# A change to a kernel

A Trainium2 kernel in Tile. Each change is traced through the code before it is run; then its result is given, and at the end why.

## The inputs

From the reference program:

~~~python
D_MODEL = 2048
BATCH = 1
SEQ = 512
DEPTH = 1
CHUNK = 64
N_MIXERS = 2
EPS = 1e-6
SSM_EXPAND = 2
D_INNER = SSM_EXPAND * D_MODEL
SSM_HEADDIM = 64
SSM_HEADS = D_INNER // SSM_HEADDIM
SSM_GROUPS = 8
SSM_HEADS_PER_GROUP = SSM_HEADS // SSM_GROUPS
SSM_STATE = 128
SSM_CONV = 4
SSD_CHUNK = CHUNK
CONV_DIM = D_INNER + 2 * SSM_GROUPS * SSM_STATE
SSM_IN = D_INNER + CONV_DIM + SSM_HEADS
DT_MIN = 1e-3
DT_MAX = 1e-1
POOL_EXPAND = 2
D_POOL = POOL_EXPAND * D_MODEL
POOL_WINDOWS = (2, 4, 8, 16)
POOL_GROUPS = len(POOL_WINDOWS)
POOL_GROUP_DIM = D_POOL // POOL_GROUPS
kernel_name = "hybrid_ssd_multiscale_pool_trunk"
_drawn_inputs = setup_inputs
def setup_inputs(seed: int = 0) -> dict:
    key = jax.random.key(seed)
    ks = jax.random.split(key, 20)
    n_a = (DEPTH + N_MIXERS - 1) // N_MIXERS
    n_b = DEPTH // N_MIXERS
    f32 = jnp.float32
    x = jax.random.normal(ks[0], (BATCH, SEQ, D_MODEL), f32)
    ln_g = 1.0 + 0.05 * jax.random.normal(ks[1], (DEPTH, D_MODEL), f32)
    final_g = 1.0 + 0.05 * jax.random.normal(ks[2], (D_MODEL,), f32)
    ssm_w_in = jax.random.normal(ks[3], (n_a, D_MODEL, SSM_IN), f32) * D_MODEL ** -0.5
    ssm_conv_w = jax.random.normal(ks[4], (n_a, SSM_CONV, CONV_DIM), f32) * SSM_CONV ** -0.5
    ssm_conv_b = 0.01 * jax.random.normal(ks[5], (n_a, CONV_DIM), f32)
    u_dt = jax.random.uniform(ks[6], (n_a, SSM_HEADS), f32)
    dt0 = jnp.exp(u_dt * (np.log(DT_MAX) - np.log(DT_MIN)) + np.log(DT_MIN))
    ssm_dt_bias = dt0 + jnp.log(-jnp.expm1(-dt0))
    ssm_a_log = jnp.log(jax.random.uniform(ks[7], (n_a, SSM_HEADS), f32, 1.0, 16.0))
    ssm_d = 1.0 + 0.1 * jax.random.normal(ks[8], (n_a, SSM_HEADS), f32)
    ssm_norm_g = 1.0 + 0.05 * jax.random.normal(ks[9], (n_a, D_INNER), f32)
    ssm_w_out = jax.random.normal(ks[10], (n_a, D_INNER, D_MODEL), f32) * D_INNER ** -0.5
    pool_w_in = jax.random.normal(ks[11], (n_b, D_MODEL, 2 * D_POOL), f32) * D_MODEL ** -0.5
    pool_w_group = jax.random.normal(ks[12], (n_b, POOL_GROUPS, POOL_GROUP_DIM, POOL_GROUP_DIM), f32) * POOL_GROUP_DIM ** -0.5
    pool_scale = 1.0 + 0.1 * jax.random.normal(ks[13], (n_b, D_POOL), f32)
    pool_w_out = jax.random.normal(ks[14], (n_b, D_POOL, D_MODEL), f32) * D_POOL ** -0.5
    return {"x": x, "ln_g": ln_g, "final_g": final_g,
            "ssm_w_in": ssm_w_in, "ssm_conv_w": ssm_conv_w, "ssm_conv_b": ssm_conv_b,
            "ssm_dt_bias": ssm_dt_bias, "ssm_a_log": ssm_a_log, "ssm_d": ssm_d,
            "ssm_norm_g": ssm_norm_g, "ssm_w_out": ssm_w_out,
            "pool_w_in": pool_w_in, "pool_w_group": pool_w_group,
            "pool_scale": pool_scale, "pool_w_out": pool_w_out}
def setup_inputs(seed=0):
    import zlib
    import numpy as np
    out = dict(_drawn_inputs(seed))
    spreads = {}
    factors = {'ssm_conv_b': 5.767}
    for name, (base, spread) in spreads.items():
        noise = np.random.default_rng([zlib.crc32(name.encode()), seed]).standard_normal(out[name].shape)
        drawn = base * np.exp(spread * noise) if base else spread * noise
        out[name] = __import__('jax').numpy.asarray(drawn.astype(out[name].dtype))
    for name, factor in factors.items():
        out[name] = (out[name] * factor).astype(out[name].dtype)
    return out
~~~

## The kernel

This version passes the check below.

~~~python
from contextlib import ExitStack
import numpy as np
import concourse.bass as bass
import concourse.tile as tile
from concourse import mybir
from concourse._compat import with_exitstack
from concourse.masks import make_identity
F32 = mybir.dt.float32
F32R = mybir.dt.float32r
AF = mybir.ActivationFunctionType
ALU = mybir.AluOpType
MANUAL = {mybir.EngineType.PE, mybir.EngineType.SP}
P = 128
L = 512
DM = 2048
KT = DM // P
DI = 4096
G = 8
H = 64
HD = 64
NC = L // P
UPG = 4
NU = G * UPG
EPS = 1e-6
@with_exitstack
def mamba_layer(ctx: ExitStack, tc: tile.TileContext, d: dict, out: bass.AP):
    nc = tc.nc
    V, S, T, Q = nc.vector, nc.scalar, nc.tensor, nc.gpsimd
    sl = slice(None)
    ctx.enter_context(tc.manual_schedule(engines=MANUAL))
    const = ctx.enter_context(tc.tile_pool(name="const", bufs=1))
    wp = ctx.enter_context(tc.tile_pool(name="wp", bufs=3))
    yp0 = ctx.enter_context(tc.tile_pool(name="yp0", bufs=2))
    dram = ctx.enter_context(tc.tile_pool(name="dram", bufs=1, space=bass.MemoryType.DRAM))
    def psum(name, bufs):
        return tc.tile_pool(name=name, bufs=bufs, space=bass.MemoryType.PSUM)
    ps_mm = ctx.enter_context(psum("ps_mm", 2))
    ph1 = ExitStack()
    sp = ph1.enter_context(tc.tile_pool(name="ssd", bufs=1))
    phx = ExitStack()
    xp = phx.enter_context(tc.tile_pool(name="xhat", bufs=1, side="right"))
    ps_tr = ph1.enter_context(psum("ps_tr", 2))
    ps_yd = ph1.enter_context(psum("ps_yd", 1))
    ps_yo = ph1.enter_context(psum("ps_yo", 1))
    ps_st = ph1.enter_context(psum("ps_st", 1))
    lng = const.tile([P, KT], F32, name="lng")
    S.dma_start(lng, d["lng"])
    one = const.tile([P, 1], F32, name="one")
    V.memset(one, 1.0)
    S.activation(one, one, AF.Identity)
    par = const.tile([P, 48 * 5 + 2 * NU], F32, name="par")
    convw = par[:, 0:192].rearrange("p (t k) -> p t k", k=4)
    convb = par[:, 192:240]
    dskip = par[:, 240:240 + NU]
    ng = par[:, 240 + NU:240 + 2 * NU]
    dab = const.tile([P, 2 * H], F32, name="dab")
    dtb, expa = dab[:, 0:H], dab[:, H:2 * H]
    def load_piece(src, shape, parts=1):
        raw = wp.tile(shape, F32, name="raw", bufs=2)
        n = shape[1] // parts
        for i in range(parts):
            nc.sync.dma_start(raw[:, i * n:(i + 1) * n, :], src[:, i * n:(i + 1) * n, :])
        return raw
    def split_piece(raw, shape, parts=1):
        hi = wp.tile(shape, F32R, name="hi")
        lo = wp.tile(shape, F32R, name="lo")
        n = shape[1] // parts
        for i in range(parts):
            c = slice(i * n, (i + 1) * n)
            S.copy(out=hi[:, c, :], in_=raw[:, c, :])
            V.tensor_tensor(out=lo[:, c, :], in0=raw[:, c, :], in1=hi[:, c, :], op=ALU.subtract)
        return hi, lo
    def rsqrt_small(dst, ssq, pool, n, width, tag, bufs=1):
        v = pool.tile([P, width], F32, name=f"{tag}_v", bufs=bufs)
        V.tensor_scalar(out=v, in0=ssq, scalar1=1.0 / n, scalar2=EPS, op0=ALU.mult, op1=ALU.add)
        r = pool.tile([P, width], F32, name=f"{tag}_r", bufs=bufs)
        S.activation(r, v, AF.Sqrt)
        V.reciprocal(r, r)
        t = pool.tile([P, width], F32, name=f"{tag}_t", bufs=bufs)
        V.tensor_tensor(out=t, in0=r, in1=r, op=ALU.mult)
        V.tensor_tensor(out=t, in0=t, in1=v, op=ALU.mult)
        V.tensor_scalar(out=t, in0=t, scalar1=-0.5, scalar2=1.5, op0=ALU.mult, op1=ALU.add)
        V.tensor_tensor(out=dst, in0=r, in1=t, op=ALU.mult)
    yscr = [dram.tile([P, UPG, L], F32, name=f"yscr{g}") for g in range(G)]
    cscr = dram.tile([H, L], F32, name="cscr")
    escr = dram.tile([H, 2 * P], F32, name="escr")
    seq = [("B", 0), ("C", 0)]
    for u in range(NU):
        if u % UPG == UPG - 1 and u + 1 < NU:
            seq += [("B", (u + 1) // UPG), ("C", (u + 1) // UPG)]
        seq += [("x", u), ("z", u)]
    tile_of = {"z": 0, "x": 32, "B": 64, "C": 72}
    at = {s: i for i, s in enumerate(seq)}
    WSH = [P, 8, P]
    OSH = [P, 2, L]
    NP = 2 * len(seq)
    pieces = {}
    def w_src(n):
        kind, i = seq[n // 2]
        return d["wi"][tile_of[kind] + i, :, (n % 2) * 8:(n % 2) * 8 + 8, :]
    def get_piece(n):
        if n in pieces:
            return
        if n < NP:
            pieces[n] = split_piece(load_piece(w_src(n), WSH), WSH)
        else:
            kb, s, k2 = (n - NP) // 8, (n - NP) // 2 % 4, n % 2
            if kb < G - 1:
                pieces[n] = split_piece(load_piece(d["wo"][kb, s, :, 2 * k2:2 * k2 + 2, :], OSH), OSH)
    xh = [xp.tile([P, L], F32R, name=f"xh{k}") for k in range(KT)]
    xl = [xp.tile([P, L], F32R, name=f"xl{k}") for k in range(KT)]
    xr2 = [sp.tile([P, L + 3], F32, name=f"xr{i}") for i in range(2)]
    xbuf = [("csb", 2, 0), ("csb", 2, 0), ("m", 1, 0), ("msh", 1, 0), ("msl", 1, 0)]
    def load_x(k2):
        name, bufs, _ = xbuf[k2 % 5]
        raw = sp.tile([P, 2, L], F32, name=name, bufs=bufs)
        n = 2 if k2 else 1
        for j in range(0, 2, n):
            nc.sync.dma_start(raw[:, j:j + n, :], d["xT"][:, 2 * k2 + j:2 * k2 + j + n, :])
        return raw
    def split_x(k2, raw):
        for j in range(2):
            k = 2 * k2 + j
            S.activation(xh[k], raw[:, j, :], AF.Identity, scale=lng[:, k:k + 1])
            V.scalar_tensor_tensor(out=xl[k], in0=raw[:, j, :], scalar=lng[:, k:k + 1],
                                   in1=xh[k].bitcast(F32), op0=ALU.mult, op1=ALU.subtract)
    sx = const.tile([P, L], F32, name="sx")
    def square_x(k2, raw):
        S.activation(raw, raw, AF.Square)
        for j in range(2):
            if k2 + j == 0:
                V.tensor_copy(out=sx, in_=raw[:, 0, :])
            else:
                V.tensor_tensor(out=sx, in0=sx, in1=raw[:, j, :], op=ALU.add)
    def mm_k(ps, w, k8, k):
        hi, lo = w
        T.matmul(ps, hi[:, k8, :], xh[k], start=k == 0, stop=False)
        T.matmul(ps, hi[:, k8, :], xl[k], start=False, stop=False)
        T.matmul(ps, lo[:, k8, :], xh[k], start=False, stop=k == KT - 1)
    ps_bc = ps_yd.tile([P, 2, L], F32, name="yd")
    w0, raws, xraw = {}, {}, {}
    def bc_raw(t, half):
        raws[t, half] = wp.tile(WSH, F32, name="raw", bufs=2)
        w0[t, half] = (wp.tile(WSH, F32R, name="hi"), wp.tile(WSH, F32R, name="lo"))
    def bc_load(t, half, c):
        nc.sync.dma_start(raws[t, half][:, c, :], w_src(2 * t + half)[:, c, :])
    def bc_split(t, half, c):
        raw, (hi, lo) = raws[t, half], w0[t, half]
        S.copy(out=hi[:, c, :], in_=raw[:, c, :])
        V.tensor_tensor(out=lo[:, c, :], in0=raw[:, c, :], in1=hi[:, c, :], op=ALU.subtract)
    q0, q1 = slice(0, 4), slice(4, 8)
    for t in range(2):
        bc_raw(t, 0)
    bc_load(0, 0, q0)
    xraw[0] = load_x(0)
    bc_load(1, 0, q0)
    xraw[1] = load_x(1)
    bc_load(0, 0, q1)
    bc_load(1, 0, q1)
    xraw[2] = load_x(2)
    for k in range(KT):
        if k == 0:
            bc_split(0, 0, q0)
            split_x(0, xraw[0])
            bc_split(1, 0, q0)
        elif k % 2 == 0:
            split_x(k // 2, xraw[k // 2])
        if k % 2 == 0:
            square_x(k // 2, xraw.pop(k // 2))
        if k == 2:
            for t in range(2):
                bc_split(t, 0, q1)
            xraw[3] = load_x(3)
        if k == 4:
            for t in range(2):
                bc_raw(t, 1)
                bc_load(t, 1, sl)
                if t == 0:
                    xraw[4] = load_x(4)
            xraw[5] = load_x(5)
        if k == 6:
            for t in range(2):
                bc_split(t, 1, q0)
            xraw[6] = load_x(6)
            xraw[7] = load_x(7)
        if k == 8:
            for t in range(2):
                bc_split(t, 1, q1)
        if k == 10:
            nc.sync.dma_start(par, d["par"])
            get_piece(4)
            nc.sync.dma_start(dab, d["dab"].partition_broadcast(P))
        if k == 12:
            get_piece(5)
        for t in range(2):
            mm_k(ps_bc[:, t, :], w0[t, k // 8], k % 8, k)
    ident = const.tile([P, P], F32, name="ident")
    make_identity(nc, ident)
    mask = const.tile([P, 3, P], F32, name="mask")
    Q.memset(mask, 1.0)
    for i in (0, 2):
        Q.affine_select(out=mask[:, i, :], in_=mask[:, i, :], compare_op=ALU.is_ge, fill=0.0, base=0,
                        pattern=[[1, P]], channel_multiplier=-1)
    tri = mask[:, 0, :]
    ones = const.tile([P, P], F32, name="ones")
    Q.memset(ones, 1.0)
    for x in xr2:
        Q.memset(x[:, 0:3], 0.0)
    rtok = const.tile([P, NC], F32, name="rtok")
    rbc = const.tile([P, L], F32, name="rbc")
    def x_norm():
        pssq = ps_tr.tile([P, L], F32, name="tr")
        for c in range(NC):
            T.matmul(pssq[:, c:c + 1], sx[:, c * P:(c + 1) * P], ones[:, 0:1], start=True, stop=True)
        rsqrt_small(rtok, pssq[:, 0:NC], const, DM, NC, "rx")
        diag = sp.tile([P, NC, P], F32, name="xs", bufs=2)
        for c in range(NC):
            V.tensor_scalar(out=diag[:, c, :], in0=ident, scalar1=rtok[:, c:c + 1], scalar2=None, op0=ALU.mult)
        def rest():
            prb = ps_tr.tile([P, L], F32, name="tr")
            for c in range(NC):
                T.matmul(prb[:, c * P:(c + 1) * P], ones, diag[:, c, :], start=True, stop=True)
            V.tensor_copy(out=rbc, in_=prb)
        return rest
    dt = const.tile([P, NC, H], F32, name="dt")
    cs = const.tile([P, NC, H], F32, name="cs")
    wl = const.tile([P, NC, H], F32, name="wl")
    win = const.tile([P, 2, H], F32, name="win")
    dts = {}
    def dt_load():
        wd = load_piece(d["wdt"], [P, KT, HD])
        wa = [sp.tile([P, KT // 2, P], F32R, name=n) for n in ("msh", "msl")]
        for i in range(2):
            c = slice(i * 8, i * 8 + 8)
            S.copy(out=wa[i][:, :, 0:H], in_=wd[:, c, :])
            V.tensor_tensor(out=wa[i][:, :, H:P], in0=wd[:, c, :], in1=wa[i][:, :, 0:H], op=ALU.subtract)
        dts["w"] = wa
    def dt_mm():
        ps = ps_tr.tile([P, L], F32, name="tr")
        for k in range(KT):
            w = dts["w"][k // 8][:, k % 8, :]
            T.matmul(ps, w, xh[k], start=k == 0, stop=False)
            T.matmul(ps, w, xl[k], start=False, stop=k == KT - 1)
        dr = sp.tile([P, L], F32, name="xs", bufs=2)
        V.tensor_tensor(out=dr, in0=ps, in1=rbc, op=ALU.mult)
        dts["r"] = dr
    def dt_softplus():
        pt = ps_tr.tile([P, NC, P], F32, name="tr")
        for c in range(NC):
            T.transpose(pt[:, c, :], dts["r"][:, c * P:(c + 1) * P], ident)
        t0 = sp.tile([P, NC, H], F32, name="z", bufs=2)
        t1 = sp.tile([P, NC, H], F32, name="y", bufs=2)
        t2 = sp.tile([P, NC, H], F32, name="z", bufs=2)
        V.tensor_tensor(out=t0, in0=pt[:, :, 0:H], in1=dtb.unsqueeze(1).to_broadcast([P, NC, H]), op=ALU.add)
        V.tensor_tensor(out=t0, in0=pt[:, :, H:P], in1=t0, op=ALU.add)
        V.scalar_tensor_tensor(out=t1, in0=t0, scalar=-1.0, in1=t0, op0=ALU.mult, op1=ALU.max)
        S.activation(t1, t1, AF.Exp, scale=-1.0)
        V.tensor_scalar(out=t2, in0=t1, scalar1=2.0, scalar2=None, op0=ALU.add)
        V.reciprocal(t2, t2)
        V.tensor_tensor(out=t1, in0=t1, in1=t2, op=ALU.mult)
        V.tensor_tensor(out=t2, in0=t1, in1=t1, op=ALU.mult)
        q = sp.tile([P, NC, H], F32, name="y", bufs=2)
        V.tensor_scalar(out=q, in0=t2, scalar1=1.0 / 17, scalar2=None, op0=ALU.mult)
        for n in (15, 13, 11, 9, 7, 5, 3):
            V.scalar_tensor_tensor(out=q, in0=q, scalar=1.0 / n, in1=t2, op0=ALU.add, op1=ALU.mult)
        V.scalar_tensor_tensor(out=q, in0=q, scalar=1.0, in1=t1, op0=ALU.add, op1=ALU.mult)
        V.tensor_scalar(out=t0, in0=t0, scalar1=0.0, scalar2=None, op0=ALU.max)
        V.scalar_tensor_tensor(out=dt, in0=q, scalar=2.0, in1=t0, op0=ALU.mult, op1=ALU.add)
        S.activation(expa, expa, AF.Exp)
        V.scalar_tensor_tensor(out=t1, in0=dt, scalar=-1.0, in1=expa.unsqueeze(1).to_broadcast([P, NC, H]),
                               op0=ALU.mult, op1=ALU.mult)
        dts["a"] = t1
    def dt_sums():
        pc = ps_tr.tile([P, NC, H], F32, name="tr")
        T.matmul(pc, tri, dts["a"], start=True, stop=True)
        V.tensor_copy(out=cs, in_=pc)
        pl = ps_tr.tile([P, NC, H], F32, name="tr")
        T.matmul(pl, ones, dts["a"], start=True, stop=True)
        V.tensor_tensor(out=wl, in0=pl, in1=cs, op=ALU.subtract)
        V.tensor_tensor(out=win[:, 0, :], in0=pl[:, 1, :], in1=wl[:, 0, :], op=ALU.add)
        V.tensor_copy(out=win[:, 1, :], in_=wl[:, 1, :])
        S.activation(win, win, AF.Exp)
    def dt_spread():
        pct = ps_tr.tile([H, NC, P], F32, name="tr")
        for c in range(NC):
            T.transpose(pct[:, c, :], cs[:, c, :], ident)
        cst = sp.tile([H, NC, P], F32, name="z", bufs=2)
        V.tensor_copy(out=cst, in_=pct)
        nc.sync.dma_start(cscr, cst.rearrange("h c l -> h (c l)"))
        ec = sp.tile([H, 2, P], F32, name="y", bufs=2)
        S.activation(ec[:, 0, :], cst[:, 2, :], AF.Exp)
        S.activation(ec[:, 1, :], cst[:, 3, :], AF.Exp, bias=cst[:, 2, P - 1:P])
        nc.sync.dma_start(escr, ec.rearrange("h c l -> h (c l)"))
    nconv = [0]
    def conv_silu(ps, t, name, bufs):
        xr = xr2[nconv[0] % 2]
        nconv[0] += 1
        V.tensor_tensor(out=xr[:, 3:L + 3], in0=ps, in1=rbc, op=ALU.mult)
        ca = sp.tile([P, L], F32, name=name, bufs=bufs)
        V.tensor_scalar(out=ca, in0=xr[:, 3:L + 3], scalar1=convw[:, t, 3:4], scalar2=convb[:, t:t + 1],
                        op0=ALU.mult, op1=ALU.add)
        for k in range(3):
            V.scalar_tensor_tensor(out=ca, in0=xr[:, k:k + L], scalar=convw[:, t, k:k + 1], in1=ca,
                                   op0=ALU.mult, op1=ALU.add)
        S.activation(ca, ca, AF.Silu)
        return ca
    def split(src, shape, name, bufs=1):
        hi = sp.tile(shape, F32R, name=name + "h", bufs=bufs)
        lo = sp.tile(shape, F32R, name=name + "l", bufs=bufs)
        S.copy(out=hi, in_=src)
        V.tensor_tensor(out=lo, in0=src, in1=hi, op=ALU.subtract)
        return hi, lo
    def mm3(o, a, b, sa, sb):
        T.matmul(o, a[0][sa], b[0][sb], start=True, stop=False)
        T.matmul(o, a[0][sa], b[1][sb], start=False, stop=False)
        T.matmul(o, a[1][sa], b[0][sb], start=False, stop=True)
    gr = [dict() for _ in range(G)]
    un = [dict() for _ in range(NU)]
    def g_b(g, ps):
        gr[g]["Bs"] = conv_silu(ps, 32 + g, "bc", 2)
        gr[g]["B"] = split(gr[g]["Bs"], [P, L], "bs")
    def g_bt(g):
        pbt = ps_tr.tile([P, 2, P], F32, name="tr")
        for c in range(2):
            T.transpose(pbt[:, c, :], gr[g]["Bs"][:, c * P:(c + 1) * P], ident)
        gr[g]["Bt"] = split(pbt, [P, 2, P], "bt", 2)
    def g_c(g, ps):
        gr[g]["C"] = split(conv_silu(ps, 40 + g, "bc", 2), [P, L], "cst", 2)
    def g_cb(g):
        cbm = sp.tile([P, 2, 3, P], F32, name="cbm")
        for i in range(2):
            pcb = ps_tr.tile([P, 3, P], F32, name="tr")
            s0 = slice(i * 2 * P, i * 2 * P + P)
            s1 = slice(i * 2 * P + P, (i + 1) * 2 * P)
            l2 = slice(i * 2 * P, (i + 1) * 2 * P)
            mm3(pcb[:, 0:2, :], gr[g]["B"], gr[g]["C"], (sl, s0), (sl, l2))
            mm3(pcb[:, 2, :], gr[g]["B"], gr[g]["C"], (sl, s1), (sl, s1))
            V.tensor_tensor(out=cbm[:, i], in0=pcb, in1=mask, op=ALU.mult)
        gr[g]["cbm"] = cbm
    def u_load(u):
        csb = sp.tile([P, 2, L], F32, name="csb", bufs=2)
        nc.sync.dma_start(csb, cscr[2 * u:2 * u + 2, :].partition_broadcast(P))
        ecs = sp.tile([P, 2 * P], F32, name="ecs", bufs=3)
        for hh in range(2):
            nc.sync.dma_start(ecs[hh * HD:hh * HD + HD, :], escr[2 * u + hh, :].partition_broadcast(HD))
        un[u]["csb"], un[u]["ecs"] = csb, ecs
    def u_decay(u):
        csb, h0, cbm = un[u]["csb"], 2 * u, gr[u // UPG]["cbm"]
        m = sp.tile([P, 2, 6 * P], F32, name="m")
        ma = m[:, :, 0:4 * P].rearrange("p c (h l) -> p c h l", h=2)
        mb = m[:, :, 4 * P:6 * P].rearrange("p c (h l) -> p c h l", h=2)
        for i in range(2):
            for hh in range(2):
                h = h0 + hh
                la = csb[:, hh, i * 2 * P:i * 2 * P + P]
                lb = csb[:, hh, i * 2 * P + P:(i + 1) * 2 * P]
                V.tensor_scalar(out=ma[:, i, hh, 0:P], in0=la, scalar1=cs[:, 2 * i, h:h + 1], scalar2=0.0,
                                op0=ALU.subtract, op1=ALU.min)
                V.tensor_scalar(out=ma[:, i, hh, P:2 * P], in0=lb, scalar1=wl[:, 2 * i, h:h + 1], scalar2=0.0,
                                op0=ALU.add, op1=ALU.min)
                V.tensor_scalar(out=mb[:, i, hh, :], in0=lb, scalar1=cs[:, 2 * i + 1, h:h + 1], scalar2=0.0,
                                op0=ALU.subtract, op1=ALU.min)
        S.activation(m, m, AF.Exp)
        for i in range(2):
            V.tensor_tensor(out=ma[:, i], in0=ma[:, i], op=ALU.mult,
                            in1=cbm[:, i, 0:2, :].rearrange("p b l -> p (b l)").unsqueeze(1).to_broadcast([P, 2, 2 * P]))
            V.tensor_tensor(out=mb[:, i], in0=mb[:, i], op=ALU.mult,
                            in1=cbm[:, i, 2, :].unsqueeze(1).to_broadcast([P, 2, P]))
        un[u]["ms"] = split(m, [P, 2, 6 * P], "ms")
    def u_x(u, ps):
        un[u]["xs"] = conv_silu(ps, u, "xs", 2)
    def u_xt(u):
        xs, h0 = un[u]["xs"], 2 * u
        pt = ps_tr.tile([P, NC, 2, HD], F32, name="tr")
        for c in range(NC):
            T.transpose(pt[:, c], xs[:, c * P:(c + 1) * P], ident)
        xd = sp.tile([P, NC, 2, HD], F32, name="xd")
        V.tensor_tensor(out=xd, in0=pt, in1=dt[:, :, h0:h0 + 2].unsqueeze(3).to_broadcast([P, NC, 2, HD]),
                        op=ALU.mult)
        xw = sp.tile([P, 2, 2, HD], F32, name="xw")
        V.tensor_tensor(out=xw, in0=xd[:, 0:2],
                        in1=win[:, :, h0:h0 + 2].unsqueeze(3).to_broadcast([P, 2, 2, HD]), op=ALU.mult)
        un[u]["xws"] = split(xw, [P, 2, 2, HD], "xws")
        un[u]["xdt"] = split(xd, [P, NC, 2, HD], "xdt")
    def u_state(u):
        pst = ps_st.tile([P, 2 * HD], F32, name="st")
        Bt, xw = gr[u // UPG]["Bt"], un[u]["xws"]
        terms = [(Bt[0], xw[0]), (Bt[0], xw[1]), (Bt[1], xw[0])]
        for c in range(2):
            for i, (a, b) in enumerate(terms):
                T.matmul(pst, a[:, c, :], b[:, c].rearrange("p h d -> p (h d)"), start=c + i == 0, stop=c + i == 3)
        un[u]["sts"] = split(pst, [P, 2 * HD], "sts")
    def u_yd(u, i):
        if i == 0:
            un[u]["pyd"] = ps_yd.tile([P, 2, 2, 2 * P], F32, name="yd")
        pyd, xs = un[u]["pyd"], un[u]["xs"]
        x, m = un[u]["xdt"], un[u]["ms"]
        terms = [(x[0], m[0]), (x[0], m[1]), (x[1], m[0])]
        for j, (a, b) in enumerate(terms):
            T.matmul(pyd[:, i].rearrange("p h l -> p (h l)"), a[:, 2 * i].rearrange("p h d -> p (h d)"),
                     b[:, i, 0:4 * P], start=j == 0, stop=False)
        for j, (a, b) in enumerate(terms):
            T.matmul(pyd[:, i, :, P:2 * P], a[:, 2 * i + 1].rearrange("p h d -> p (h d)"),
                     b[:, i, 4 * P:6 * P].rearrange("p (h l) -> p h l", h=2), start=False, stop=j == 2)
        if i == 1:
            y = sp.tile([P, L], F32, name="y", bufs=2)
            for hh in range(2):
                r = slice(hh * HD, hh * HD + HD)
                V.scalar_tensor_tensor(out=y[r].rearrange("p (c l) -> p c l", c=2),
                                       in0=xs[r].rearrange("p (c l) -> p c l", c=2),
                                       scalar=dskip[r, u:u + 1], in1=pyd[r, :, hh, :],
                                       op0=ALU.mult, op1=ALU.add)
            un[u]["y"] = y
    def u_z(u, ps):
        z = sp.tile([P, L], F32, name="z", bufs=2)
        V.tensor_tensor(out=z, in0=ps, in1=rbc, op=ALU.mult)
        S.activation(z, z, AF.Silu)
        un[u]["z"] = z
    def u_yo(u):
        y, ecs = un[u]["y"], un[u]["ecs"]
        pyo = ps_yo.tile([P, 2 * P], F32, name="yo")
        mm3(pyo, un[u]["sts"], gr[u // UPG]["C"], (sl,), (sl, slice(2 * P, L)))
        V.tensor_tensor(out=ecs, in0=pyo, in1=ecs, op=ALU.mult)
        V.tensor_tensor(out=y[:, 2 * P:L], in0=y[:, 2 * P:L], in1=ecs, op=ALU.add)
        V.tensor_tensor(out=y, in0=y, in1=un[u]["z"], op=ALU.mult)
        nc.sync.dma_start(yscr[u // UPG][:, u % UPG, :], y)
        sq = sp.tile([P, L], F32, name="z", bufs=2)
        if u == 0:
            S.activation(sx, y, AF.Square)
        else:
            S.activation(sq, y, AF.Square)
            V.tensor_tensor(out=sx, in0=sx, in1=sq, op=ALU.add)
    ev = {}
    def add(step, f, *a):
        ev.setdefault(step, []).append((f, a))
    for g in range(G):
        b = at["B", g] * KT
        if g:
            add(b + 25, g_bt, g)
            add(b + 52, g_cb, g)
    for u in range(NU):
        b = at["x", u] * KT
        if u > 1:
            add(b - 14, u_load, u)
            add(b + 5, u_decay, u)
            add(b + 25, u_xt, u)
            add(b + 33, u_state, u)
            add(b + 34, u_yd, u, 0)
            add(b + 36, u_yd, u, 1)
            add(b + 42, u_yo, u)
        elif u == 1:
            add(b + 6, u_load, u)
            add(b + 21, u_decay, u)
            add(b + 25, u_xt, u)
            add(b + 33, u_state, u)
            add(b + 34, u_yd, u, 0)
            add(b + 36, u_yd, u, 1)
            add(b + 42, u_yo, u)
        else:
            add(b + 34, u_xt, u)
            add(b + 40, u_decay, u)
            add(b + 42, u_state, u)
            add(b + 50, u_yd, u, 0)
            add(b + 51, u_yd, u, 1)
            add(b + 55, u_yo, u)
    def run(step):
        for f, a in ev.pop(step, ()):
            f(*a)
    def finish(n, ps):
        kind, i = seq[n]
        {"B": g_b, "C": g_c, "x": u_x, "z": u_z}[kind](i, ps)
    def load_y(kb, pool):
        yh, yl = [], []
        for k2 in range(2):
            yr = pool.tile([P, 2, L], F32, name="yr", bufs=1)
            nc.sync.dma_start(yr, yscr[kb][:, 2 * k2:2 * k2 + 2, :])
            h = pool.tile([P, 2, L], F32R, name="yh", bufs=2)
            lo = pool.tile([P, 2, L], F32R, name="yl", bufs=2)
            for j in range(2):
                kk = kb * 4 + k2 * 2 + j
                S.activation(h[:, j, :], yr[:, j, :], AF.Identity, scale=ng[:, kk:kk + 1])
                V.scalar_tensor_tensor(out=lo[:, j, :], in0=yr[:, j, :], scalar=ng[:, kk:kk + 1],
                                       in1=h[:, j, :].bitcast(F32), op0=ALU.mult, op1=ALU.subtract)
                yh.append(h[:, j, :])
                yl.append(lo[:, j, :])
        return yh, yl
    ys = {}
    def first_y():
        ys[0] = load_y(0, yp0)
    add(len(seq) * KT - 24, first_y)
    b0 = 2 * KT
    st = {}
    def norm_a():
        st["rest"] = x_norm()
    def norm_b():
        st["rest"]()
        finish(0, ps_bc[:, 0, :])
        finish(1, ps_bc[:, 1, :])
    add(b0 + 3, dt_load)
    add(b0 + 5, norm_a)
    add(b0 + 14, norm_b)
    add(b0 + 16, dt_mm)
    add(b0 + 17, g_bt, 0)
    add(b0 + 20, dt_softplus)
    add(b0 + 24, g_cb, 0)
    add(b0 + 30, dt_sums)
    add(b0 + 32, dt_spread)
    add(b0 + 32, u_load, 0)
    for n in range(2, len(seq)):
        ps = None
        for k in range(KT):
            if k % 8 == 0:
                get_piece(2 * n + k // 8 + 2)
            run(n * KT + k)
            if ps is None:
                ps = ps_mm.tile([P, L], F32, name="mm")
            mm_k(ps, pieces[2 * n + k // 8], k % 8, k)
            if k % 8 == 7:
                del pieces[2 * n + k // 8]
        finish(n, ps)
    phx.close()
    op = ctx.enter_context(tc.tile_pool(name="op", bufs=1, side="right"))
    acc = [op.tile([P, DM], F32, name=f"acc{t}") for t in range(NC)]
    step = len(seq) * KT
    def mm_o(ps, y, w, t):
        tt = slice(t * P, (t + 1) * P)
        for k in range(4):
            hi, lo = w[k // 2]
            hi, lo = hi[:, k % 2, :], lo[:, k % 2, :]
            T.matmul(ps, y[0][k][:, tt], hi, start=k == 0, stop=False)
            T.matmul(ps, y[0][k][:, tt], lo, start=False, stop=False)
            T.matmul(ps, y[1][k][:, tt], hi, start=False, stop=k == 3)
    def y_norm():
        pssq = ps_tr.tile([P, L], F32, name="tr")
        for c in range(NC):
            T.matmul(pssq[:, c:c + 1], sx[:, c * P:(c + 1) * P], ones[:, 0:1], start=True, stop=True)
        rsqrt_small(ry, pssq[:, 0:NC], const, DI, NC, "ry")
    ry = const.tile([P, NC], F32, name="ry")
    ps_o = ps_mm
    add(max(ev) + 8, y_norm)
    wlast = []
    def last_piece(i):
        s, k2 = i // 2, i % 2
        raw = load_piece(d["wo"][G - 1, s, :, 2 * k2:2 * k2 + 2, :], OSH)
        hi = fp.tile(OSH, F32R, name=f"hi{i}")
        lo = fp.tile(OSH, F32R, name=f"lo{i}")
        S.copy(out=hi, in_=raw)
        V.tensor_tensor(out=lo, in0=raw, in1=hi, op=ALU.subtract)
        wlast.append((hi, lo))
    for kb in range(G - 1):
        for s in range(4):
            n0 = NP + (kb * 4 + s) * 2
            for t in range(NC):
                if t % 2 == 0:
                    get_piece(n0 + 2 + t // 2)
                    if kb == G - 2:
                        last_piece(2 * s + t // 2)
                if s == 1 and t == 0:
                    ys[kb + 1] = load_y(kb + 1, yp0 if kb % 2 else op)
                for k in range(4):
                    run(step)
                    step += 1
                c = slice(s * L, (s + 1) * L)
                a = acc[t][:, c]
                if kb == 1:
                    xt = fp.tile([P, L], F32, name="xt", bufs=3)
                    nc.sync.dma_start(xt, d["x"][t * P:(t + 1) * P, c])
                    V.scalar_tensor_tensor(out=a, in0=a, scalar=ry[:, t:t + 1], in1=xt, op0=ALU.mult, op1=ALU.add)
                ps = ps_o.tile([P, L], F32, name="mm")
                mm_o(ps, ys[kb], (pieces[n0], pieces[n0 + 1]), t)
                if kb == 0:
                    S.copy(out=a, in_=ps)
                else:
                    V.scalar_tensor_tensor(out=a, in0=ps, scalar=ry[:, t:t + 1], in1=a, op0=ALU.mult, op1=ALU.add)
            del pieces[n0], pieces[n0 + 1]
        if kb == 0:
            assert not ev
            ph1.close()
            ps_o = ctx.enter_context(psum("ps_o", 6))
            fp = ctx.enter_context(tc.tile_pool(name="fp", bufs=1))
            fg = fp.tile([P, DM], F32, name="fg")
            nc.sync.dma_start(fg, d["fg"].partition_broadcast(P))
    kb = G - 1
    for t in range(NC):
        ss = fp.tile([P, 4], F32, name="ss", bufs=2)
        for s in range(4):
            ps = ps_o.tile([P, L], F32, name="mm")
            mm_o(ps, ys[kb], wlast[2 * s:2 * s + 2], t)
            a = acc[t][:, s * L:(s + 1) * L]
            V.scalar_tensor_tensor(out=a, in0=ps, scalar=ry[:, t:t + 1], in1=a, op0=ALU.mult, op1=ALU.add)
            sq = fp.tile([P, L], F32, name="sq", bufs=2)
            S.activation(sq, a, AF.Square, accum_out=ss[:, s:s + 1])
            V.tensor_tensor(out=a, in0=a, in1=fg[:, s * L:(s + 1) * L], op=ALU.mult)
        s1 = fp.tile([P, 1], F32, name="s1", bufs=2)
        V.tensor_reduce(out=s1, in_=ss, axis=mybir.AxisListType.X, op=ALU.add)
        ro = fp.tile([P, 1], F32, name="ro", bufs=2)
        rsqrt_small(ro, s1, fp, DM, 1, "ro", 2)
        for i in range(2):
            c = slice(i * (DM // 2), (i + 1) * (DM // 2))
            if i == 0:
                V.tensor_scalar(out=acc[t][:, c], in0=acc[t][:, c], scalar1=ro, scalar2=None, op0=ALU.mult)
            else:
                S.activation(acc[t][:, c], acc[t][:, c], AF.Identity, scale=ro)
            nc.sync.dma_start(out[t * P:(t + 1) * P, c], acc[t][:, c])
def layout(x, ln_g, final_g, w_in, conv_w, conv_b, dt_bias, a_log, dsk, norm_g, w_out):
    c = np.ascontiguousarray
    w = w_in[0]
    return {
        "x": c(x[0]),
        "xT": c(x[0].T.reshape(KT, P, L).transpose(1, 0, 2)),
        "lng": c(ln_g[0].reshape(KT, P).T),
        "fg": c(final_g),
        "wi": c(w[:, :10240].reshape(KT, P, 80, P).transpose(2, 1, 0, 3)),
        "wdt": c(w[:, 10240:].reshape(KT, P, H).transpose(1, 0, 2)),
        "par": c(np.concatenate([conv_w[0].reshape(4, 48, P).transpose(2, 1, 0).reshape(P, 192),
                                 conv_b[0].reshape(48, P).T, np.repeat(dsk[0], HD).reshape(NU, P).T,
                                 norm_g[0].reshape(NU, P).T], axis=1)),
        "dab": c(np.concatenate([dt_bias[0], a_log[0]])),
        "wo": c(w_out[0].reshape(G, 4, P, 4, L).transpose(0, 3, 2, 1, 4)),
    }
def kernel(x, ln_g, final_g, ssm_w_in, ssm_conv_w, ssm_conv_b, ssm_dt_bias, ssm_a_log, ssm_d,
           ssm_norm_g, ssm_w_out, **unused):
    import concourse.bacc as bacc
    from concourse.bass_utils import run_bass_kernel_spmd
    arrays = layout(*[np.asarray(a) for a in (x, ln_g, final_g, ssm_w_in, ssm_conv_w, ssm_conv_b,
                                              ssm_dt_bias, ssm_a_log, ssm_d, ssm_norm_g, ssm_w_out)])
    nc = bacc.Bacc("TRN2", target_bir_lowering=False, num_devices=1)
    d = {n: nc.dram_tensor(f"in_{n}", a.shape, mybir.dt.from_np(a.dtype), kind="ExternalInput").ap()
         for n, a in arrays.items()}
    out = nc.dram_tensor("out", (L, DM), F32, kind="ExternalOutput").ap()
    with tile.TileContext(nc) as tc:
        mamba_layer(tc, d, out)
    r = run_bass_kernel_spmd(nc, [{f"in_{n}": a for n, a in arrays.items()}], core_ids=[0])
    return r.results[0]["out"].reshape(1, L, DM)
~~~

## The check

Each version is built for the chip and then run in the instruction-level simulator with its race detector on. The run must end, and the outputs must be finite and agree with the reference within bounds. A version can fail by a data race, a semaphore race, a deadlock, NaN or inf, wrong values, a read of memory that it has not written, or a refusal by the build. The simulator fills memory that was never written with NaN and refuses most reads of bytes that still belong to an earlier tile. Tile gives a tile its slot at its first write; tiles of one tag take their slots in the order in which the code first writes them, while other ready work may be reordered; a deadlock over slots is found when the kernel is built. The race detector takes semaphore waits and drains, with what follows from them, as order. Queue order serves between TensorE's matmuls and transposes, except in the row-tile case below; on another engine it does not order a compute instruction's write after an earlier compute instruction's read, whatever the distance. It also counts as data races, when nothing orders them, two engines on one PSUM bank and 32-partition quadrant, reads included; two matmuls from different row tiles of one tiling mode into one bank and quadrant; and two Pool instructions in which different Q7 cores both read or both write the same 16 partitions, the cores being counted from each operand's start partition. A wait on an engine's compute instruction covers its earlier compute instructions. Most reads of SBUF or PSUM bytes last written under another tensor's name are refused, padding included.

## Change 1, to the kernel above

~~~diff
--- before.py
+++ after.py
@@ -442,27 +442,27 @@
         b = at["x", u] * KT
         if u > 1:
             add(b - 14, u_load, u)
-            add(b + 5, u_decay, u)
+            add(b + (5 if u > 2 else 14), u_decay, u)
             add(b + 25, u_xt, u)
             add(b + 33, u_state, u)
             add(b + 34, u_yd, u, 0)
             add(b + 36, u_yd, u, 1)
             add(b + 42, u_yo, u)
         elif u == 1:
-            add(b + 6, u_load, u)
-            add(b + 21, u_decay, u)
+            add(b + 13, u_load, u)
             add(b + 25, u_xt, u)
+            add(b + 31, u_decay, u)
             add(b + 33, u_state, u)
-            add(b + 34, u_yd, u, 0)
-            add(b + 36, u_yd, u, 1)
-            add(b + 42, u_yo, u)
+            add(b + 44, u_yd, u, 0)
+            add(b + 45, u_yd, u, 1)
+            add(b + 48, u_yo, u)
         else:
-            add(b + 34, u_xt, u)
-            add(b + 40, u_decay, u)
-            add(b + 42, u_state, u)
-            add(b + 50, u_yd, u, 0)
-            add(b + 51, u_yd, u, 1)
-            add(b + 55, u_yo, u)
+            add(b + 45, u_xt, u)
+            add(b + 52, u_decay, u)
+            add(b + 53, u_state, u)
+            add(b + 61, u_yd, u, 0)
+            add(b + 62, u_yd, u, 1)
+            add(b + 66, u_yo, u)
     def run(step):
         for f, a in ev.pop(step, ()):
             f(*a)
@@ -487,7 +487,7 @@
     ys = {}
     def first_y():
         ys[0] = load_y(0, yp0)
-    add(len(seq) * KT - 24, first_y)
+    add(len(seq) * KT - 60, first_y)
     b0 = 2 * KT
     st = {}
     def norm_a():
@@ -503,9 +503,9 @@
     add(b0 + 17, g_bt, 0)
     add(b0 + 20, dt_softplus)
     add(b0 + 24, g_cb, 0)
-    add(b0 + 30, dt_sums)
-    add(b0 + 32, dt_spread)
-    add(b0 + 32, u_load, 0)
+    add(b0 + 42, dt_sums)
+    add(b0 + 44, dt_spread)
+    add(b0 + 44, u_load, 0)
     for n in range(2, len(seq)):
         ps = None
         for k in range(KT):
@@ -553,8 +553,8 @@
             for t in range(NC):
                 if t % 2 == 0:
                     get_piece(n0 + 2 + t // 2)
-                    if kb == G - 2:
-                        last_piece(2 * s + t // 2)
+                if kb > 2 and s % 2 and t == 1:
+                    last_piece(2 * (kb - 3) + s // 2)
                 if s == 1 and t == 0:
                     ys[kb + 1] = load_y(kb + 1, yp0 if kb % 2 else op)
                 for k in range(4):
@@ -583,6 +583,7 @@
     kb = G - 1
     for t in range(NC):
         ss = fp.tile([P, 4], F32, name="ss", bufs=2)
+        xg = op.tile([P, DM], F32, name="xg")
         for s in range(4):
             ps = ps_o.tile([P, L], F32, name="mm")
             mm_o(ps, ys[kb], wlast[2 * s:2 * s + 2], t)
@@ -590,7 +591,7 @@
             V.scalar_tensor_tensor(out=a, in0=ps, scalar=ry[:, t:t + 1], in1=a, op0=ALU.mult, op1=ALU.add)
             sq = fp.tile([P, L], F32, name="sq", bufs=2)
             S.activation(sq, a, AF.Square, accum_out=ss[:, s:s + 1])
-            V.tensor_tensor(out=a, in0=a, in1=fg[:, s * L:(s + 1) * L], op=ALU.mult)
+            V.tensor_tensor(out=xg[:, s * L:(s + 1) * L], in0=a, in1=fg[:, s * L:(s + 1) * L], op=ALU.mult)
         s1 = fp.tile([P, 1], F32, name="s1", bufs=2)
         V.tensor_reduce(out=s1, in_=ss, axis=mybir.AxisListType.X, op=ALU.add)
         ro = fp.tile([P, 1], F32, name="ro", bufs=2)
@@ -598,10 +599,10 @@
         for i in range(2):
             c = slice(i * (DM // 2), (i + 1) * (DM // 2))
             if i == 0:
-                V.tensor_scalar(out=acc[t][:, c], in0=acc[t][:, c], scalar1=ro, scalar2=None, op0=ALU.mult)
+                V.tensor_scalar(out=xg[:, c], in0=xg[:, c], scalar1=ro, scalar2=None, op0=ALU.mult)
             else:
-                S.activation(acc[t][:, c], acc[t][:, c], AF.Identity, scale=ro)
-            nc.sync.dma_start(out[t * P:(t + 1) * P, c], acc[t][:, c])
+                S.activation(xg[:, c], xg[:, c], AF.Identity, scale=ro)
+            (nc.sync, nc.scalar)[i].dma_start(out[t * P:(t + 1) * P, c], xg[:, c])
 def layout(x, ln_g, final_g, w_in, conv_w, conv_b, dt_bias, a_log, dsk, norm_g, w_out):
     c = np.ascontiguousarray
     w = w_in[0]
~~~

### Trace

1. The hunks in order.
- Unit events: u=2 decay moves to b+14. u=1 becomes load b+13, xt b+25, decay b+31, state b+33, yd b+44/45, yo b+48. u=0 becomes xt b+45, decay b+52, state b+53, yd b+61/62, yo b+66. Tags touched: csb, ecs, m, msh/msl, xd, xw, xws, xdt, sts, xs, y, z; PSUM tr, yd, st, yo.
- `first_y` moves to step len(seq)*KT-60; pool yp0.
- `dt_sums`, `dt_spread` and `u_load` 0 move to b0+42, b0+44, b0+44; tags tr, z, y, csb, ecs; const tiles cs, wl, win; cscr, escr.
- `last_piece` is called under `kb > 2 and s % 2 and t == 1`; tags raw and hi{i}/lo{i}.
- The tail gets `xg`, 8 KiB in pool op, as product and output source; the second half is stored from `nc.scalar`.

2. Steps in numbers. The sequence is B0, C0, x0, z0, x1, z1, x2, z2, B1, C1, x3, ..., so at["x",u] is 2, 4, 6, 10.
- dt: softplus 52, g_cb(0) 56, sums 74, spread and load(0) 76.
- u0: xt 77, decay 84, state 85, yd 93/94, yo 98.
- u1: load 77, xt 89, decay 95, state 97, yd 108/109, yo 112.
- u2: load 82, decay 110, xt 121, state 129, yd 130/132, yo 138.
- u3 has load 146, decay 165.
- The `finish` calls come after steps 47 (x0), 63 (z0), 79 (x1), 95 (z1), 111 (x2).

Producers precede readers: `win` and `cs` (74) come before xt(0) (77) and decay(0) (84). The cscr write (76) precedes load(0), which was added later in the same step's list. x1 (79) precedes xt(1) (89), z0 (63) precedes yo(0), and z1 (95) precedes yo(1).

3. Can the `csb` load block SP for ever? `bufs=2`: csb0 and csb1 are written at 76 and 77. csb2 is loaded at 82, while csb0's reader `V.tensor_scalar(out=ma[...], in0=la, ...)` of decay(0) comes at 84. SP is in manual order, so its queue stands at csb2 until decay(0) has run. Decay(0) needs csb0, cs, wl, cbm(0), the m slot and msh/msl, whose last holder is `wa`, read by `dt_mm` at 48. None needs an SP transfer issued after 82 or a later PE step. Vector work is not manual, so it proceeds; SP resumes. Load(3) at 146 follows decay(1) and decay(2). No cycle.

4. `ms` has one buffer per half. ms(0) is written at 84 and read by yd(0) at 93/94. ms(1) is written at 95 and read at 108/109. ms(2) is written at 110, after step 109; that is what `5 if u > 2 else 14` secures. ms(3) comes at 165, after yd(2) at 132. Order of uses is monotone.

5. `xdt` has one buffer, and xt(1) at 89 now comes before yd(0) at 93/94, its previous reader. Does PE wait on itself? The transposes of xt(1) write `pt` in tr; V's `xd` product frees it, and xd(0) was freed by the split at 77. Only `split(xd, ..., "xdt")` waits for yd(0,1). The PE steps 89 to 94 need xdt(0), ms(0) and piece 11, all emitted earlier; xdt(1) is first needed at 108. State(1) at 97 needs xws(1), whose slot state(0) released at 85, and that split precedes the xdt split in the code. No cycle.

6. `sts`: sts(0) is read by yo(0) at 98; the split for sts(1) is emitted at 97. The matmuls of state(1) write `pst`, whose previous contents were evacuated at 85, so PE passes 97 and runs the yo(0) matmuls, which need sts(0) and C(0). Then the split proceeds; its reader is at 112. sts(2) is at 129. Closed.

7. `xs`, `bufs=2`, is the narrow one. First writes: diag (37), x0 (47), dr (48), x1 (79), x2 (111). x0 now lives until yd(0,1) at 94, and PE needs x1 at xt(1), step 89. If x1 had to take x0's slot, PE would wait at 89 for its own step 94. Which slot is free at 79? diag was last read by `rest` at 46, so dr takes that slot; dr was last read by the transposes in `dt_softplus` at 52. Tile allocates from a pool of free slots at first write, so x1 gets dr's slot. x2 at 111 gets x0's, freed at 94. At no time are three live. This closes on allocation from free slots, not on a fixed rotation.

8. `z`: t0, t2 (52), z0 (63), cst (76), z1 (95), sq(1) (112). At 95 z0 is live until 98, but cst ended with its two `Exp` activations and DMA at 76, so z1 has a slot. sq(0) is never written, since u == 0 uses `sx`. sq(1) takes z0's slot. `y`: t1 now lives until `dt_sums` at 74; ec (76) takes q's slot, free since 52. y0 (94) ends at 98, y1 (109) at 112. `ecs` has three slots for three loads. All fit.

9. PSUM: yd has one buffer; pyd(0) is evacuated after 94 and pyd(1) starts at 108. The tr tiles (pc, pl, pct, pt) are each read by V at once. ps_mm for x1 is read by `conv_silu` without waiting for PE. No bank is newly shared.

10. `first_y` runs at 1280-60 = 1220. yscr[0] was last written at yo(3), step 160+42 = 202, and `ng` was loaded in the prologue. y_norm still falls at 1290+8 = 1298, inside kb 0, so `assert not ev` holds.

11. `last_piece`: kb 3..6 with s 1 and 3 give 2*(kb-3)+s//2 = 0,1,2,...,7, in order, so `wlast` keeps its indexing `wlast[2 * s:2 * s + 2]`. `fp` exists since kb 0. Each hi{i}/lo{i} has its own slot, so the raw slot is released without waiting for PE.

12. Space in the last phase, bytes per partition, tiles padded to 32. const: 64+32+1216+512+2048+512+1536+512+32+2048+96+3072+512+128 = 12320. wp: 8192+12288+12288 = 32768. yp0: 4096+8192+8192 = 20480. fp: 8192+6144+65536+4096+384 = 84352. op: 32768+20480+8192 = 61440. Total 211360. The Trainium skill's SBUF page gives 224-16, about 208 KiB, which is about 212,800; about 1,400 remain. During kb 0 op's 61440 stays below xhat's 65536, so it fits beside ssd.

13. Tail arithmetic. The four products `xg[:, s * L:(s + 1) * L]` = a*fg cover all 2048 columns before either half is scaled by ro; `sq` still reads `a` without fg. The result is a*fg*ro as before. xg has one buffer: V's first write for t+1 waits for both stores of t, which depend only on ro(t) and older work. The two stores write disjoint columns of `out`. The DMA page allows plain transfers from ACT, and Tile supplies the wait between the activation and its store.

14. Weighing: no fault was followed to a failure. The riskiest change is x1 in `xs` with xt(1) ahead of yd(0), closed by dr's free slot after `dt_softplus`. Next is the margin of about 1,400 bytes. The forecast is that the version passes, with a slot deadlock as the main residual.

Verdict before the run: it passes the check (chance of passing: 87 in 100).

### Result

The version passed the check.

## Why change 1 passed

A near version read memory that it had not written, or went out of bounds:

~~~text
RuntimeError: Attempt to read data for sbuf tensor win_377 (id: 79) accessed memory that's uninitialized
~~~

From that version to this one:

~~~diff
--- before.py
+++ after.py
@@ -458,5 +458,5 @@
             add(b + 48, u_yo, u)
         else:
-            add(b + 34, u_xt, u)
+            add(b + 45, u_xt, u)
             add(b + 52, u_decay, u)
             add(b + 53, u_state, u)
@@ -584,4 +584,5 @@
     for t in range(NC):
         ss = fp.tile([P, 4], F32, name="ss", bufs=2)
+        xg = op.tile([P, DM], F32, name="xg")
         for s in range(4):
             ps = ps_o.tile([P, L], F32, name="mm")
@@ -591,5 +592,5 @@
             sq = fp.tile([P, L], F32, name="sq", bufs=2)
             S.activation(sq, a, AF.Square, accum_out=ss[:, s:s + 1])
-            V.tensor_tensor(out=a, in0=a, in1=fg[:, s * L:(s + 1) * L], op=ALU.mult)
+            V.tensor_tensor(out=xg[:, s * L:(s + 1) * L], in0=a, in1=fg[:, s * L:(s + 1) * L], op=ALU.mult)
         s1 = fp.tile([P, 1], F32, name="s1", bufs=2)
         V.tensor_reduce(out=s1, in_=ss, axis=mybir.AxisListType.X, op=ALU.add)
@@ -599,8 +600,8 @@
             c = slice(i * (DM // 2), (i + 1) * (DM // 2))
             if i == 0:
-                V.tensor_scalar(out=acc[t][:, c], in0=acc[t][:, c], scalar1=ro, scalar2=None, op0=ALU.mult)
+                V.tensor_scalar(out=xg[:, c], in0=xg[:, c], scalar1=ro, scalar2=None, op0=ALU.mult)
             else:
-                S.activation(acc[t][:, c], acc[t][:, c], AF.Identity, scale=ro)
-            nc.sync.dma_start(out[t * P:(t + 1) * P, c], acc[t][:, c])
+                S.activation(xg[:, c], xg[:, c], AF.Identity, scale=ro)
+            (nc.sync, nc.scalar)[i].dma_start(out[t * P:(t + 1) * P, c], xg[:, c])
 def layout(x, ln_g, final_g, w_in, conv_w, conv_b, dt_bias, a_log, dsk, norm_g, w_out):
     c = np.ascontiguousarray
~~~

The change delays `dt_sums` from b0+30 to b0+42. With b0 = 32 that is step 74. `dt_sums` is the only writer of `win`: `V.tensor_tensor(out=win[:, 0, :], ...)`, `V.tensor_copy(out=win[:, 1, :], ...)` and `S.activation(win, win, AF.Exp)`. The reader for unit 0 is `u_xt`, in `in1=win[:, :, h0:h0 + 2]`. `at["x", 0]` is 2, so b = 32, and `add(b + 45, u_xt, u)` puts that read at step 77, three steps after the write.

The near version kept `add(b + 34, u_xt, u)`, step 66. Its `win` multiply is therefore emitted eight steps ahead of the write at 74, and the message names exactly that tensor: "sbuf tensor win_377" is "uninitialized". Tile tracks dependences in the order in which the code is written, so a read that precedes its only write gets no edge to it. `dt`, the other operand of `u_xt`, is written in `dt_softplus` at step 52 and was ready either way.

In the kernel before the change, the sums at 62 preceded the read at 66. The `xg` lines of the same diff do not touch `win`.

On a chip. No chip run of this version is shown, and a pass in the simulator leaves that open.

The trace in hindsight. The forecast was right. Step 2 decided it: "`win` and `cs` (74) come before xt(0) (77)" is the ordering the near version broke, and its numbers recount correctly. The pass also settles the doubts over slots of `xs` (step 7), `xdt` (step 5) and the about 1,400 bytes left (step 12).



Step 7 rests on allocation from free slots, which no printed line fixes.

To carry over. When a change delays a step that is the sole writer of a tile kept for the whole kernel, compute the absolute step of each reader and confirm that every one is still emitted after that write.
